# A change to a kernel

A Trainium2 kernel in raw Bass. Each change is traced through the code before it is run; then its result is given, and at the end why.

## The inputs

From the reference program:

~~~python
D_MODEL = 1024
BATCH = 1
SEQ = 1024
DEPTH = 1
DEC_BATCH = 8
DEC_SEQ = 8
PAST_LEN = 2048
PAGE_SIZE = 128
ATTN_HEADS = 8
HEAD_DIM = 64
ATTN_WIDTH = ATTN_HEADS * HEAD_DIM
N_KV_HEADS = 2
KV_GROUP = ATTN_HEADS // N_KV_HEADS
IDX_HEADS = 8
IDX_DIM = 64
INDEX_TOPK = 256
ROPE_THETA = 500000.0
Q_BLOCK = 128
CONV_CH = D_MODEL - ATTN_WIDTH
CONV_WIDTH = 31
D_FF = 4 * D_MODEL
RMS_EPS = 1e-6
LN_EPS = 1e-5
IN_SIZES = (ATTN_WIDTH, N_KV_HEADS * HEAD_DIM, N_KV_HEADS * HEAD_DIM,
            IDX_HEADS * IDX_DIM, IDX_DIM, IDX_HEADS, CONV_CH, CONV_CH)
D_IN = sum(IN_SIZES)
kernel_name = 'hymba_conformer_dsa_decoder_step'
_drawn_inputs = setup_inputs
def setup_inputs(seed: int = 0) -> dict:
    key = jax.random.key(seed)
    ks = jax.random.split(key, 24)
    n_pages = PAST_LEN // PAGE_SIZE
    n_used = DEC_BATCH * n_pages
    n_pool = n_used + n_used // 4
    nrm = jax.random.normal
    f32 = jnp.float32
    page_table = jax.random.permutation(ks[0], n_pool)[:n_used].reshape(DEC_BATCH, n_pages).astype(jnp.int32)
    return {
        'x_prompt': nrm(ks[1], (BATCH, SEQ, D_MODEL), f32),
        'x_sample': nrm(ks[2], (DEC_BATCH, DEC_SEQ, D_MODEL), f32),
        'cache_k': nrm(ks[3], (DEPTH, n_pool, PAGE_SIZE, N_KV_HEADS, HEAD_DIM), f32),
        'cache_v': nrm(ks[4], (DEPTH, n_pool, PAGE_SIZE, N_KV_HEADS, HEAD_DIM), f32),
        'cache_idx_k': nrm(ks[5], (DEPTH, n_pool, PAGE_SIZE, IDX_DIM), f32),
        'state_conv': 0.5 * nrm(ks[6], (DEPTH, DEC_BATCH, CONV_WIDTH - 1, CONV_CH), f32),
        'page_table': page_table,
        'norm_mix_pre': 1.0 + 0.05 * nrm(ks[7], (DEPTH, D_MODEL), f32),
        'w_in': nrm(ks[8], (DEPTH, D_MODEL, D_IN), f32) * D_MODEL ** -0.5,
        'conv_dw_w': nrm(ks[9], (DEPTH, CONV_WIDTH, CONV_CH), f32) * CONV_WIDTH ** -0.5,
        'conv_dw_b': 0.02 * nrm(ks[10], (DEPTH, CONV_CH), f32),
        'conv_ln_g': 1.0 + 0.05 * nrm(ks[11], (DEPTH, CONV_CH), f32),
        'conv_ln_b': 0.02 * nrm(ks[12], (DEPTH, CONV_CH), f32),
        'w_out': nrm(ks[13], (DEPTH, ATTN_WIDTH + CONV_CH, D_MODEL), f32) * (ATTN_WIDTH + CONV_CH) ** -0.5,
        'norm_mix_post': 1.0 + 0.05 * nrm(ks[14], (DEPTH, D_MODEL), f32),
        'norm_mlp_pre': 1.0 + 0.05 * nrm(ks[15], (DEPTH, D_MODEL), f32),
        'w_up': nrm(ks[16], (DEPTH, D_MODEL, D_FF), f32) * D_MODEL ** -0.5,
        'w_down': nrm(ks[17], (DEPTH, D_FF, D_MODEL), f32) * D_FF ** -0.5,
        'norm_mlp_post': 1.0 + 0.05 * nrm(ks[18], (DEPTH, D_MODEL), f32),
    }
def setup_inputs(seed=0):
    import zlib
    import numpy as np
    out = dict(_drawn_inputs(seed))
    spreads = {}
    factors = {'conv_ln_b': 3.777}
    for name, (base, spread) in spreads.items():
        noise = np.random.default_rng([zlib.crc32(name.encode()), seed]).standard_normal(out[name].shape)
        drawn = base * np.exp(spread * noise) if base else spread * noise
        out[name] = __import__('jax').numpy.asarray(drawn.astype(out[name].dtype))
    for name, factor in factors.items():
        out[name] = (out[name] * factor).astype(out[name].dtype)
    return out
~~~

## The kernel

This version passes the check below. Parts that the changes do not touch are left out, as marked.

~~~python
from contextlib import ExitStack
import numpy as np
import concourse.bass as bass
from concourse import mybir
F32 = mybir.dt.float32
BF16 = mybir.dt.bfloat16
U32 = mybir.dt.uint32
I32 = mybir.dt.int32
ALU = mybir.AluOpType
ACT = mybir.ActivationFunctionType
AX_X = mybir.AxisListType.X
P = 128
D = 1024
KC = D // P
SEQ = 1024
NB = 8
NT = 8
T = SEQ + NB * NT
RT = SEQ // P + 1
PAST = 2048
PAGE = 128
NPG = PAST // PAGE
RUN = PAST // P
KEYS = PAST + NT
HD = 64
NH = 8
NKV = 2
GRP = NH // NKV
TOPK = 256
CCH = 512
CC = CCH // P
CW = 31
HIST = CW - 1
# ... lines 34 to 41 left out
GRP_COLS = (512, HD + 2 * P + NH, 512)
GRP_OFF = (0, 512, 512 + GRP_COLS[1])
# ... lines 44 to 46 left out
TCH = ((0, 384), (384, 384), (768, T - 768))
# ... lines 48 to 58 left out
MK_OFF = [P * (i * (i + 1) // 2) for i in range(SEQ // P)]
# ... lines 60 to 67 stand in the diff
        ps = whole.enter_context(nc.psum_tensor("ps", [P, 8, 512], F32))
        bank = [ps[:, i, :] for i in range(8)]
        def sb_in(stack, name, shape, dt=F32):
            return stack.enter_context(nc.sbuf_tensor(name, shape, dt))
        def sem(name):
            return whole.enter_context(nc.semaphore(name))
        m = {}
        m["identf"] = sb_in(whole, "identf", [P, P])
        m["identb"] = sb_in(whole, "identb", [P, P], BF16)
        m["moT"] = sb_in(whole, "moT", [P, KC, T])
# ... lines 78 to 84 stand in the diff
            with ExitStack() as indexer:
                m["qi_even"] = sb_in(indexer, "qi_even", [P, NH // 2, T], F32R)
                m["qi_odd"] = sb_in(indexer, "qi_odd", [P, NH // 2, T], F32R)
                m["kiH"] = sb_in(indexer, "kiH", [P, T], F32R)
# ... lines 89 to 102 stand in the diff
                m["wring"] = sb_in(st, "wring", [P, 2, KC, 512])
# ... lines 104 to 111 left out
def phase_project(nc, st, sem, sb_in, ps, bank, m, a, out):
    identf, hT, wring, gvec, neghalf = m["identf"], m["hT"], m["wring"], m["gvec"], m["neghalf"]
# ... lines 114 to 148 left out
    s_w = [sem(f"p_w{i}") for i in range(2)]
# ... lines 150 to 153 left out
    s_tr = sem("p_tr")
    s_te = sem("p_te")
    s_z = sem("p_z")
    s_ze = sem("p_ze")
# ... lines 158 to 165 left out
    s_zero = sem("p_zero")
# ... lines 167 to 170 left out
    s_s = sem("p_s")
# ... lines 172 to 202 left out
    with nc.Block() as block:
# ... lines 204 to 438 left out
        def _(dve):
# ... lines 440 to 449 left out
            def take_t(u):
# ... lines 451 to 471 left out
                elif g == 1:
                    nc.vector.tensor_copy(kiH[0:HD, cols], src[0:HD, 0, :])
                    nc.vector.tensor_copy(kiH[HD:P, cols], src[0:HD, 0, :])
                    if i == RT - 1:
                        rows = src[0:HD, 0, :].rearrange("p (r b t) -> p r b t", b=2, t=NT)
# ... lines 477 to 501 left out
            for k, (i, h) in enumerate(steps):
# ... lines 503 to 506 left out
                if h == 0:
                    nc.vector.tensor_scalar(o, relus[:, k % 2, 0:n], w, None, ALU.mult).then_inc(s_acc, 1)
                else:
                    dve.wait_ge(s_acc, k)
                    nc.vector.scalar_tensor_tensor(out=o, in0=relus[:, k % 2, 0:n], scalar=w, in1=o,
                                                   op0=ALU.mult, op1=ALU.add).then_inc(s_acc, 1)
# ... lines 513 to 517 left out
            for c, (s, n) in enumerate(key_chunks(KEYS)):
                dve.wait_ge(s_sw, NPAIR * (c + 1))
                if s < PAST:
                    nc.vector.tensor_copy(scoresS[:, s:s + n], bank[c % 2][0:NB * NT, 0:n]).then_inc(s_se, 1)
# ... lines 522 to 556 stand in the diff
    cs = sb_in(st, "csq", [P, 2, RT, HALF])
# ... lines 558 to 578 left out
    s_w = [sem(f"s_w{i}") for i in range(3)]
# ... lines 580 to 587 stand in the diff
    s_cand = sem("s_cand")
# ... lines 589 to 593 left out
    s_tr = sem("s_tr")
    s_te = sem("s_te")
    s_tq = sem("s_tq")
    s_tqe = sem("s_tqe")
    s_z = sem("s_z")
    s_ze = sem("s_ze")
    s_ro = sem("s_ro")
    s_rot = sem("s_rot")
    s_u = sem("s_u")
    s_g = sem("s_g")
    s_um = sem("s_um")
    s_un = sem("s_un")
# ... lines 606 to 612 left out
    def shaped(j, x, s):
        x = x[0:sets[j][0], s]
        return x.rearrange("n (p r) -> n p r", r=RUN) if j == NSET - 1 and s.start == 0 else x
    CONSTS = 6
    BITS = 31
    uunits = [(n, c) for c in range(CC) for n in range(len(TCH))]
    behind = {}
# ... lines 620 to 627 stand in the diff
        def _(sp):
            wr = a["w_rows"].rearrange("(k p) n -> p k n", p=P)
            wu = a["w_u"].rearrange("(k p) n -> p k n", p=P)
            sp.dma_start(wring[:, 0, :, :], wu[:, :, 0:512]).then_inc(s_w[0], 16)
            for name, dst in (("bits", bits), ("allones", allones), ("start", start), ("goal", goal),
                              ("causal", causal), ("cs", cs)):
# ... lines 634 to 652 stand in the diff
            for q, (n, c) in enumerate(uunits):
# ... lines 654 to 669 stand in the diff
                x1, x2 = zz[:, :, 0:HALF], zz[:, :, HALF:ROT]
                cos = cs[0:n, 0, i, :].unsqueeze(1).broadcast_to([n, NH, HALF])
                sin = cs[0:n, 1, i, :].unsqueeze(1).broadcast_to([n, NH, HALF])
                t = [rt[0:n, i % 2, k, :].rearrange("p (h d) -> p h d", d=HALF) for k in range(4)]
                pool.wait_ge(s_ze, i + 1)
                if i >= 2:
                    pool.wait_ge(s_rot, i - 1)
                nc.gpsimd.tensor_tensor(t[0], x1, cos, ALU.mult).then_inc(s_ro, 1)
                nc.gpsimd.tensor_tensor(t[1], x2, sin, ALU.mult).then_inc(s_ro, 1)
                nc.gpsimd.tensor_tensor(t[2], x2, cos, ALU.mult).then_inc(s_ro, 1)
                nc.gpsimd.tensor_tensor(t[3], x1, sin, ALU.mult).then_inc(s_ro, 1)
                pool.wait_ge(s_ro, 5 * i + 4)
# ... lines 682 to 708 stand in the diff
                nc.scalar.activation(m["qT"][:, :, i * P:i * P + n],
                                     bank[i % 2].rearrange("p (c t) -> p c t", c=4)[:, :, 0:n], ACT.Copy,
                                     scale=SCALE).then_inc(s_tqe, 1)
            def take_q(i):
                n = rows_of(i)
                act.wait_ge(s_z, i + 1)
                if i >= 3:
                    act.wait_ge(s_tq, i - 2)
                nc.scalar.copy(z[0:n, i % 3, :], bank[2 + i % 6][0:n, 0:QC]).then_inc(s_ze, 1)
            def take_u(q):
                n, c = uunits[q]
                t0, w = TCH[n]
                wp = min(w, SEQ - t0)
                b0 = 2 + 2 * (q % 3)
                act.wait_ge(s_u, q + 1)
# ... lines 724 to 733 stand in the diff
                    n, sc, mk = sets[j]
# ... lines 735 to 737 left out
                if it == HIST_BIT:
# ... lines 739 to 744 left out
            act.wait_ge(s_tr, HEV + 1)
            nc.scalar.copy(tail[0:HIST, 0, :], bank[0][0:HIST, :]).then_inc(s_te, 1)
            act.wait_ge(s_tr, HEV + 2)
            nc.scalar.copy(tail[0:SROWS, 1, :], bank[1][0:SROWS, :]).then_inc(s_te, 1)
            for it in sorted(behind):
                if it >= BITS:
                    for q in behind[it]:
                        take_u(q)
            taken = [i for it, i in q_behind.items() if it < BITS]
            for i in range(RT + 3):
                if i < RT and i not in taken:
# ... lines 756 to 765 stand in the diff
                pe.wait_ge(s_h, 16)
                for e in range(HEV):
                    r = NB // HEV * HIST
# ... lines 769 to 772 left out
            def turn_q(i):
                n = rows_of(i)
                pe.wait_ge(s_rot, i + 1)
                if i >= 2:
                    pe.wait_ge(s_tqe, i - 1)
                for c in range(GRP):
                    last = nc.tensor.transpose(bank[i % 2][:, c * P:c * P + n], z[0:n, i % 3, c * P:(c + 1) * P],
                                               identf[0:n, 0:n])
                last.then_inc(s_tq, 1)
            for q, (n, c) in enumerate(uunits):
                t0, w = TCH[n]
                pe.wait_ge(s_w[c // 2], 16)
                if q >= 3:
                    pe.wait_ge(s_g, q - 2)
# ... lines 787 to 791 left out
                last.then_inc(s_u, 1)
                if q == 1:
                    turn_history()
            def turn_new_rows():
# ... lines 796 to 802 stand in the diff
                last.then_inc(s_tr, 1)
            pe.wait_ge(s_w[2], 16)
            for i in range(RT):
                n = rows_of(i)
                if i >= 6:
                    pe.wait_ge(s_ze, i - 5)
                else:
                    pe.wait_ge(s_g, len(uunits) - 2 + i // 2)
# ... lines 811 to 813 left out
                last.then_inc(s_z, 1)
                if i == 5:
                    turn_new_rows()
                    pe.wait_ge(s_te, HEV + 2)
                    turn_q(0)
# ... lines 819 to 826 stand in the diff
            for i in range(SEQ // P):
# ... lines 828 to 832 left out
            nc.vector.memset(flip[:].bitcast(F32), 0.0).then_inc(s_init, 1)
# ... lines 834 to 840 stand in the diff
                    n, sc, mk = sets[j]
                    last = nc.vector.tensor_scalar(mk, sc, against[0:n, j:j + 1].bitcast(F32), None, op, ALU.add,
# ... lines 843 to 848 left out
            dve.wait_ge(s_keep, 1)
# ... lines 850 to 865 stand in the diff
                dve.wait_ge(s_keep, 2 * it + 2)
                nc.vector.tensor_tensor(keep[:], keepf[:], bit, ALU.mult).then_inc(s_keep, 1)
                dve.wait_ge(s_keep, 2 * it + 3)
# ... lines 869 to 897 left out
            dve.wait_ge(s_cnt, counted[0])
# ... lines 899 to 904 stand in the diff
                if q >= 2:
                    dve.wait_ge(s_tadd, q - 1)
                for s, _, src in tie_parts(j):
                    last = nc.vector.tensor_scalar(shaped(j, tie[q % 2], s), src, thr[0:n, j:j + 1], None, ALU.is_equal)
# ... lines 909 to 913 left out
                nc.vector.scalar_tensor_tensor(out=tie[q % 2][0:n, 0:w], in0=order[0:n, 0:w], scalar=need[0:n, j:j + 1],
                                               in1=tie[q % 2][0:n, 0:w], op0=ALU.is_le, op1=ALU.mult).then_inc(s_t, 1)
                dve.wait_ge(s_t, 3 * q + 4)
                for s, dst, _ in tie_parts(j):
# ... lines 918 to 924 stand in the diff
    NPAIR = NB // 2
    NBLK = SEQ // P
# ... lines 927 to 932 left out
    vpage0 = sb_in(st, "vpage0", [P, 2, RUN * P])
# ... lines 934 to 936 left out
    probS = sb_in(st, "probS", [P, KEYS])
    late = sb_in(st, "late", [P, 2 * NKV * SEQ])
# ... lines 939 to 943 left out
    with ExitStack() as prompt:
        qS = sb_in(prompt, "qS", [P, 2, NKV, GRP, P], F32R)
# ... lines 946 to 952 stand in the diff
    NST = (NPG + 1) * P
# ... lines 954 to 961 stand in the diff
    s_vn = sem("a_vn")
    s_z = sem("a_z")
    s_bq = sem("a_bq")
    s_kp = [sem(f"a_kp{i}") for i in range(2)]
    s_vp = [sem(f"a_vp{i}") for i in range(2)]
    s_s = sem("a_s")
# ... lines 968 to 987 left out
    s_sn = sem("a_sn")
# ... lines 989 to 996 stand in the diff
    s_var = sem("a_var")
    s_ve = sem("a_ve")
    s_rs = sem("a_rs")
    s_dg = sem("a_dg")
# ... lines 1001 to 1005 left out
    NHD = len(heads)
# ... lines 1007 to 1019 left out
    with nc.Block() as block:
# ... lines 1021 to 1026 left out
        def _(pool):
            def load(cache, dst, b, s):
                pool.indirect_dma_start(out=dst, out_offset=None,
                                        in_=cache.rearrange("a (q r) c -> (a q) (r c)", r=RUN),
                                        in_offset=bass.IndirectOffsetOnAxis(ap=page_row[:, b:b + 1], axis=0)
                                        ).then_inc(s, 16)
            for kv in range(NKV):
                nc.gpsimd.memset(kL[(1 - kv) * HD:(2 - kv) * HD, kv, :].bitcast(F32), 0.0).then_inc(s_kz, 1)
            pool.wait_ge(s_kz, NKV)
# ... lines 1036 to 1043 stand in the diff
                r = rows_of(tiles[-1])
                if r < P:
                    nc.gpsimd.tensor_tensor(lnv[0:r, 1, tiles[-1]:tiles[-1] + 1], lnv[0:r, 0, tiles[-1]:tiles[-1] + 1],
                                            neghalf[0:r, :], ALU.pow)
                    tiles = tiles[:-1]
                cols = slice(tiles[0], tiles[-1] + 1)
                nc.gpsimd.tensor_tensor(lnv[:, 1, cols], lnv[:, 0, cols], neghalf[:].broadcast_to([P, len(tiles)]),
                                        ALU.pow).then_inc(s_rs, 1)
            def load_keys(pr):
# ... lines 1053 to 1071 stand in the diff
                    pool.wait_ge(s_so, k)
                    for b in (2 * k + 2, 2 * k + 3):
                        load(a["cache_v"], vpage[(k + 1) % 2][:, b % 2, :], b, s_vp[(k + 1) % 2])
# ... lines 1075 to 1079 left out
        def _(act):
            def take_turn(e):
                j, b0, nb = turns[e]
# ... lines 1083 to 1092 left out
            def query_high(r):
# ... lines 1094 to 1096 left out
                for kv in range(NKV):
                    rows = slice(kv * HD, (kv + 1) * HD)
# ... lines 1099 to 1130 left out
            def squares(n):
                t0, w = TCH[n]
# ... lines 1133 to 1135 left out
                nc.scalar.activation(sq[:, :, 0:w], conv[:, :, t0:t0 + w], ACT.Square).then_inc(s_sq, 1)
            def swish(n):
                t0, w = TCH[n]
                act.wait_ge(s_nm, n + 1)
                for c in range(CC):
# ... lines 1141 to 1145 left out
                    nc.scalar.activation(gate[:, q % CC, 0:w], y, ACT.Sigmoid, scale=g, bias=b)
                    nc.scalar.activation(y, y, ACT.Identity, scale=g, bias=b).then_inc(s_y, 1)
            def exponentials(k):
                act.wait_ge(s_sm, k + 1)
# ... lines 1150 to 1156 stand in the diff
            act.wait_ge(s_t, len(turns))
# ... lines 1158 to 1173 left out
        def _(pe):
# ... lines 1175 to 1187 left out
            def turn(j):
                pe.wait_ge(s_p, j + 1)
                for e in head_turns[j]:
                    _, b0, nb = turns[e]
# ... lines 1192 to 1270 left out
            def pair_values(pr):
                pe.wait_ge(s_se, SP_TURNS * (pr + 1))
                pe.wait_ge(s_vp[pr % 2], 16 * 2 * (pr // 2 + 1))
# ... lines 1274 to 1282 left out
                last.then_inc(s_so, 1)
# ... lines 1284 to 1291 stand in the diff
                for c in range(CC):
                    last = nc.tensor.matmul(ln_wide[:, 0:w], ones[:], conv[:, c, t0:t0 + w],
# ... lines 1294 to 1304 left out
            def spread_sigma(n):
                pe.wait_ge(s_dg, n + 1)
# ... lines 1307 to 1321 left out
            for k in range(NPAIR):
# ... lines 1323 to 1333 left out
                nc.tensor.transpose(bank[7][:, P:2 * P], aoS[:, k % 2, :], identf[:]).then_inc(s_sa, 1)
                if k + 2 < NPAIR:
                    turn_pages(k + 2, 1)
                if k >= 1:
                    pe.wait_ge(s_sf, 2 * (k + 1))
# ... lines 1339 to 1345 stand in the diff
            def place(r):
# ... lines 1347 to 1349 left out
                nc.vector.tensor_tensor(moT[:, 0:GRP, i * P:(i + 1) * P],
                                        bank[6 + r % 2].rearrange("p (g t) -> p g t", t=P),
                                        rwide[:].rearrange("p (g t) -> p g t", t=P), ALU.mult).then_inc(s_am, 1)
            def query_low(r):
                i = heads[r * NH][0]
                for kv in range(NKV):
                    rows, low = slice(kv * HD, (kv + 1) * HD), slice((1 - kv) * HD, (2 - kv) * HD)
                    dve.wait_ge(s_qh, NKV * r + kv + 1)
                    nc.vector.tensor_tensor(qS[low, r % 2, kv, :, :], qT[rows, :, i * P:(i + 1) * P],
                                            qS[rows, r % 2, kv, :, :], ALU.subtract).then_inc(s_ql, 1)
            dve.wait_ge(s_kz, NKV)
            query_low(0)
            for kv in range(NKV):
                rows = slice(kv * HD, (kv + 1) * HD)
                dve.wait_ge(s_kh, 2 * kv + 1)
                nc.vector.tensor_tensor(kL[rows, kv, :], kT[rows, 0:SEQ], kH[rows, kv, :],
                                        ALU.subtract).then_inc(s_kl, 1)
            for j in range(NHD + 6):
                if j < NHD:
                    i, g, kv = heads[j]
                    n = P * (i + 1)
                    dve.wait_ge(s_s, j + 1)
                    if j >= 4:
                        dve.wait_ge(s_p, j - 3)
                    nc.vector.tensor_reduce(mx[:, j % 4:j % 4 + 1],
                                            ps[:, 2 * (j % 2):2 * (j % 2) + 2, :].rearrange("p b n -> p (b n)")[:, 0:n],
# ... lines 1376 to 1382 stand in the diff
                    place(j // NH - 1)
            dve.wait_ge(s_z, 1)
            for kv in range(NKV):
                rows = slice(kv * HD, (kv + 1) * HD)
                nc.vector.tensor_copy(bq[rows, :, kv, :, :].rearrange("p b g t -> p g b t"),
                                      qT[rows, :, SEQ:T].rearrange("p g (b t) -> p g b t", t=NT)).then_inc(s_bq, 1)
            def normalise(n):
                t0, w = TCH[n]
                dve.wait_ge(s_bc, n + 1)
                nc.vector.tensor_tensor(conv[:, :, t0:t0 + w], conv[:, :, t0:t0 + w],
                                        ln_wide[:, 0:w].unsqueeze(1).broadcast_to([P, CC, w]),
                                        ALU.mult).then_inc(s_nm, 1)
            def centre(n):
                t0, w = TCH[n]
# ... lines 1397 to 1411 left out
            def on_diagonal(n):
# ... lines 1413 to 1419 left out
                last.then_inc(s_dg, 1)
            def swish_product(n):
                t0, w = TCH[n]
                for c in range(CC):
                    q = n * CC + c
                    dve.wait_ge(s_y, q + 1)
                    y = conv[:, c, t0:t0 + w]
                    nc.vector.tensor_tensor(y, y, gate[:, q % CC, 0:w], ALU.mult).then_inc(s_done, 1)
            def maximum(k):
                dve.wait_ge(s_ss, k + 1)
# ... lines 1430 to 1436 stand in the diff
                    dve.wait_ge(s_st, e + 1)
                    if q == 0 and k >= 1:
                        dve.wait_ge(s_so, k)
                    if e == 0:
                        dve.wait_ge(s_o, NHD // NKV)
# ... lines 1442 to 1459 left out
                for kv in range(NKV):
                    rows = slice(kv * HD, (kv + 1) * HD)
                    src = bank[7][rows, P:2 * P].rearrange("p (b k g t) -> p b k g t", b=2, k=NKV, g=GRP)
                    dst = moT[rows, 0:GRP, SEQ + 2 * k * NT:SEQ + 2 * (k + 1) * NT].rearrange(
# ... lines 1464 to 1470 left out
def phase_out_mlp(nc, st, sem, sb_in, ps, bank, m, a, out):
    identf, moT, gvec, neghalf = m["identf"], m["moT"], m["gvec"], m["neghalf"]
# ... lines 1473 to 1475 left out
    NTC = len(TCH)
    xhi = sb_in(st, "xhi", [P, KC, T], F32R)
    xlo = sb_in(st, "xlo", [P, KC, T], F32R)
# ... lines 1479 to 1497 left out
    s_g = sem("o_g")
# ... lines 1499 to 1502 left out
    s_mhi = sem("o_mhi")
# ... lines 1504 to 1534 left out
    UPS, DNS = FG * NTC, KC * NTC
# ... lines 1536 to 1541 stand in the diff
    def groups(eng, body):
# ... lines 1543 to 1553 left out
    with nc.Block() as block:
        @block.sync
        def _(sp):
            def load(n, par, src, w):
                if not (isinstance(n, int) and n < 2):
                    sp.wait_ge(s_wlo, n - 1)
                sp.dma_start(wraw[:, par, :].rearrange("p (k n) -> p k n", n=w), src).then_inc(s_raw[par], 16)
            wo = a["w_out"].rearrange("(k p) n -> p k n", p=P)
            up = a["w_up"].rearrange("(k p) n -> p k n", p=P)
# ... lines 1563 to 1586 left out
        def _(pool):
# ... lines 1588 to 1604 left out
            for s in range(RT + 1):
# ... lines 1606 to 1609 left out
                if s < RT:
# ... lines 1611 to 1613 left out
                    nc.gpsimd.tensor_tensor(x2[0:r, s, :], x2[0:r, s, :], y[0:r, s % 2, :], ALU.add).then_inc(s_x2, 1)
# ... lines 1615 to 1622 left out
        def _(act):
            def high(g, j, slot_of):
                before = j // 2 if g is None else (KC + j) // 2 + g * (UPG // 2)
                act.wait_ge(s_raw[j % 2], (before + 1) * 16)
                if slot_of:
# ... lines 1628 to 1634 stand in the diff
                high(None, n + 1, (None, n - 1) if n >= 1 else None)
                for c, (t0, w) in enumerate(TCH):
# ... lines 1637 to 1640 left out
                    nc.scalar.copy(acc[:, n, t0:t0 + w], bank[b % NBK][:, 0:w]).then_inc(s_oe, 1)
# ... lines 1642 to 1695 left out
        def _(pe):
# ... lines 1697 to 1739 left out
            def body(g, first, last_):
                for j in range(UPG):
# ... lines 1742 to 1747 left out
                    for q, c in outs:
                        t0, w = TCH[c]
# ... lines 1750 to 1775 left out
        @block.vector
# ... lines 1777 to 1783 stand in the diff
                if s < RT:
# ... lines 1785 to 1788 left out
                    nc.vector.scalar_tensor_tensor(out=y[0:r, s % 2, :], in0=both(s)[0:r, :],
                                                   scalar=stat[0:r, 0, 2, s:s + 1], in1=gpost[0:r, :], op0=ALU.mult,
                                                   op1=ALU.mult).then_inc(s_n, 1)
# ... lines 1792 to 1812 left out
            def body(g, first, last):
# ... lines 1814 to 1821 left out
                for b in range(DNS):
                    t0, w = TCH[b % NTC]
                    dve.wait_ge(s_dn, g * DNS + b + 1)
                    src, dst = bank[(UPS + b) % NBK][:, 0:w], acc[:, b // NTC, t0:t0 + w]
# ... lines 1826 to 1885 left out
    q, k, v, qi, ki, wi, ua, ub = np.split(w_in, np.cumsum([512, P, P, 512, HD, NH, CCH])[:7], axis=1)
# ... lines 1887 to 1924 left out
~~~

## The check

Each version is built for the chip and then run in the instruction-level simulator with its race detector on. The run must end, and the outputs must be finite and agree with the reference within bounds. A version can fail by a data race, a semaphore race, a deadlock, NaN or inf, wrong values, a read of memory that it has not written, or a refusal by the build. The simulator fills memory that was never written with NaN and refuses most reads of bytes that still belong to an earlier tile. The race detector takes semaphore waits and drains, with what follows from them, as order. Queue order serves between TensorE's matmuls and transposes, except in the row-tile case below; on another engine it does not order a compute instruction's write after an earlier compute instruction's read, whatever the distance. It also counts as data races, when nothing orders them, two engines on one PSUM bank and 32-partition quadrant, reads included; two matmuls from different row tiles of one tiling mode into one bank and quadrant; and two Pool instructions in which different Q7 cores both read or both write the same 16 partitions, the cores being counted from each operand's start partition. A wait on an engine's compute instruction covers its earlier compute instructions. Most reads of SBUF or PSUM bytes last written under another tensor's name are refused, padding included.

## Change 1, to the kernel above

~~~diff
--- before.py
+++ after.py
@@ -60,8 +60,16 @@
 MK_COLS = P * (SEQ // P) * (SEQ // P + 1) // 2
 ACT_SETS = (2, 5, 6)
 SIDE_PACE = 2.0
-DVE_CC = CC - 1
-CONV_PROMPT = (0, 0, 0, 0, 1, 1, 1, 2)
+PH = 8
+CG = P // PH
+NCG = CC * PH
+XP = (HIST + 2 + SEQ) // PH
+XS = (HIST + 2 + NT) // PH
+XT = XP + NB * XS
+XRUN = XT - XS + 1
+XO = T // PH
+STEPS = 5
+CONV_BANK = 3
 NSET = len(SEL_BLOCKS) + 1
 def build(nc, a, out):
     with ExitStack() as whole:
@@ -78,7 +86,6 @@
         m["gvec"] = sb_in(whole, "gvec", [P, 2 * KC + CC * 3])
         m["page_row"] = sb_in(whole, "page_row", [P, NB], I32)
         m["page_rep"] = sb_in(whole, "page_rep", [P, 2 * NB], I32)
-        m["dw"] = sb_in(whole, "dw", [P, CC, CW])
         m["neghalf"] = sb_in(whole, "neghalf", [P, 1])
         with ExitStack() as qkv:
             F32R = mybir.dt.float32r
@@ -89,14 +96,12 @@
                 m["kiL"] = sb_in(indexer, "kiL", [P, T], F32R)
             m["qT"] = sb_in(qkv, "qT", [P, GRP, T])
             m["mask"] = sb_in(qkv, "mask", [P, MK_COLS], BF16)
-            ubuf = sb_in(qkv, "ubuf", [P, CC * (HIST + SEQ) + CC * NB * (HIST + NT)])
+            m["up"] = sb_in(qkv, "up", [P, NCG, XT])
             m["kT"] = sb_in(qkv, "kT", [P, T])
             m["v"] = sb_in(qkv, "v", [P, RT, P])
             m["maskS"] = sb_in(qkv, "maskS", [NB * NT, KEYS], BF16)
             m["rep"] = sb_in(qkv, "rep", [NB * NT, NB // 2, P])
             m["repb"] = sb_in(qkv, "repb", [NB * NT, NB // 2, P], BF16)
-            m["u"] = ubuf[:, 0:CC * (HIST + SEQ)].rearrange("p (c t) -> p c t", c=CC)
-            m["us"] = ubuf[:, CC * (HIST + SEQ):].rearrange("p (c b t) -> p c b t", c=CC, b=NB)
             with ExitStack() as st:
                 m["hT"] = sb_in(st, "hT", [P, KC, T])
                 m["scoresS"] = sb_in(st, "scoresS", [NB * NT, KEYS])
@@ -522,35 +527,26 @@
                 else:
                     nc.vector.tensor_tensor(scoresS[:, s:s + n], bank[c % 2][0:NB * NT, 0:n], limS[:],
                                             ALU.min).then_inc(s_se, 1)
-def convolution(nc, m, s_cv):
-    conv, u, dw, gvec = m["moT"][:, CC:KC, :], m["u"], m["dw"], m["gvec"]
-    taps = [0]
-    def convolve(dve, n):
-        for k in range(taps[0], min(taps[0] + n, DVE_CC * CW)):
-            c, j = divmod(k, CW)
-            o, src = conv[:, c, 0:SEQ], u[:, c, j:j + SEQ]
-            if j == 0:
-                nc.vector.tensor_scalar(o, src, dw[:, c, 0:1], gvec[:, 2 * KC + c:2 * KC + c + 1],
-                                        ALU.mult, ALU.add).then_inc(s_cv, 1)
-            else:
-                dve.wait_ge(s_cv, k)
-                nc.vector.scalar_tensor_tensor(out=o, in0=src, scalar=dw[:, c, j:j + 1], in1=o,
-                                               op0=ALU.mult, op1=ALU.add).then_inc(s_cv, 1)
-            taps[0] = k + 1
-    return convolve
 def phase_select(nc, st, sem, sb_in, ps, bank, m, a, out):
     identf, hT, wring, gvec = m["identf"], m["hT"], m["wring"], m["gvec"]
     moT, mask, maskS, scoresS = m["moT"], m["mask"], m["maskS"], m["scoresS"]
-    u, us = m["u"], m["us"]
+    up = m["up"]
     scores = moT[:, 0:CC, :].rearrange("p c t -> p (c t)")
     conv = moT[:, CC:KC, :]
-    wq = sb_in(st, "wq", [P, KC, GRP_COLS[2]])
+    upr = conv.rearrange("p c t -> p (c t)")[:, 0:CC * PH * XP].rearrange("p (c s x) -> p c s x", c=CC, s=PH)
+    usm = sb_in(st, "usm", [P, CC, PH, NB * XS])
+    wq = wring[:, 0, :, :]
     SROWS = NB * NT
     QC = GRP_COLS[2]
-    gate = sb_in(st, "gate", [P, 2, 384])
+    stage = sb_in(st, "stage", [P, 3 * STEPS * P])
+    gate = stage[:, 0:768].rearrange("p (b t) -> p b t", b=2)
+    ua = stage[:, 768:1536].rearrange("p (b t) -> p b t", b=2)
+    wdiag = stage[:].rearrange("p (b n) -> p b n", b=3)
+    dwp = sb_in(st, "dwp", [P, NCG, STEPS * PH])
+    eye = sb_in(st, "eye", [P, CG])
+    ulast = sb_in(st, "ulast", [P, CC, HIST])
     unew = sb_in(st, "unew", [P, CC, SROWS])
     hist = sb_in(st, "hist", [NB * HIST // 2, 2, CCH])
-    tapS = sb_in(st, "tapS", [P, CC, NB, NT])
     tail = hist
     z = sb_in(st, "zq", [P, 3, QC])
     rt = sb_in(st, "rtq", [P, 2, 4, NH * HALF])
@@ -580,8 +576,13 @@
     s_h = sem("s_h")
     s_ho = sem("s_ho")
     s_dw = sem("s_dw")
-    s_cv = m["s_cv"] = sem("s_cv")
-    s_cs = sem("s_cs")
+    s_zero = sem("s_zero")
+    s_eye = sem("s_eye")
+    s_in = [sem(f"s_in{i}") for i in range(2)]
+    s_dg = sem("s_dg")
+    s_cg = sem("s_cg")
+    s_ce = sem("s_ce")
+    s_co = [sem(f"s_co{i}") for i in range(2)]
     s_init = sem("s_init")
     s_cnt = sem("s_cnt")
     s_acnt = sem("s_acnt")
@@ -620,8 +621,9 @@
     for q in range(len(uunits)):
         behind.setdefault(int((q + 1) * SIDE_PACE) + 1, []).append(q)
     q_behind = {int(len(uunits) * SIDE_PACE + 1.4 * (i + 1)) + 1: i for i in range(3)}
-    FIRST_TAP = int(len(TCH) * SIDE_PACE) + 3
     HIST_BIT = 4
+    NCB = -(-NCG // CONV_BANK)
+    conv_groups = lambda k: range(CONV_BANK * k, min(CONV_BANK * (k + 1), NCG))
     HEV = 2
     with nc.Block() as block:
         @block.sync
@@ -634,19 +636,45 @@
                 sp.dma_start(dst[:], a[name]).then_inc(s_c, 16)
             sp.dma_start(wring[:, 1, :, :], wu[:, :, 512:1024]).then_inc(s_w[1], 16)
             sp.dma_start(hist[:], a["state_conv"].rearrange("(s r) c -> r s c", s=2)).then_inc(s_h, 16)
-            sp.dma_start(m["dw"][:], a["dw"]).then_inc(s_dw, 16)
-            sp.dma_start(wq[:], wr[:, :, GRP_OFF[2]:]).then_inc(s_w[2], 16)
+            sp.wait_ge(s_u, len(uunits) // 2)
+            sp.dma_start(wq, wr[:, :, GRP_OFF[2]:]).then_inc(s_w[2], 16)
+            sp.wait_ge(s_zero, 3)
+            for s in range(PH):
+                y0 = PH + 1 - s
+                for q in range(PH):
+                    sp.dma_start(dwp[s * CG:(s + 1) * CG, q * CC:(q + 1) * CC, y0:y0 + CW],
+                                 a["dw"][q * CG:(q + 1) * CG, :, :]).then_inc(s_dw, 16)
             st_rows = a["state_conv"].rearrange("(b r) c -> b r c", b=NB)
             sp.dma_start(out["conv_s"][:, 0:HIST - NT, :], st_rows[:, NT:HIST, :]).then_inc(s_ho, 16)
+            sp.wait_ge(s_um, len(uunits))
+            sp.wait_ge(s_un, 1)
+            sp.wait_ge(s_te, HEV)
+            for q in range(PH):
+                for s in range(PH):
+                    rows, groups = slice(s * CG, (s + 1) * CG), slice(q * CC, (q + 1) * CC)
+                    sp.dma_start(up[rows, groups, 0:XP], upr[q * CG:(q + 1) * CG, :, s, :]).then_inc(s_in[q // 4], 16)
+                    sp.dma_start(up[rows, groups, XP:XT], usm[q * CG:(q + 1) * CG, :, s, :]).then_inc(s_in[q // 4], 16)
             sp.wait_ge(s_te, HEV + 1)
             sp.dma_start(out["conv_p"], tail[0:HIST, 0, :]).then_inc(s_ho, 16)
             sp.wait_ge(s_te, HEV + 2)
             for b in range(NB):
                 sp.dma_start(out["conv_s"][b, HIST - NT:HIST, :], tail[b * NT:(b + 1) * NT, 1, :]).then_inc(s_ho, 16)
+            for i in range(2):
+                sp.wait_ge(s_in[i], 16 * 8 * PH)
+            for q in range(PH):
+                sp.wait_ge(s_ce, -(-CC * (q + 1) // CONV_BANK))
+                for r in range(PH):
+                    o = PH - 1 - r
+                    sp.dma_start(conv[q * CG:(q + 1) * CG, :, o * XO:(o + 1) * XO],
+                                 up[r * CG:(r + 1) * CG, q * CC:(q + 1) * CC, 0:XO]).then_inc(s_co[q // 4], 16)
             sp.wait_ge(s_ho, 16 * (2 + NB))
+            for i in range(2):
+                sp.wait_ge(s_co[i], 16 * 4 * PH)
         @block.gpsimd
         def _(pool):
-            nc.gpsimd.memset(u[:, :, 0:HIST], 0.0)
+            nc.gpsimd.memset(usm[:], 0.0).then_inc(s_zero, 1)
+            nc.gpsimd.memset(upr[:, :, :, 0:(HIST + 2) // PH], 0.0).then_inc(s_zero, 1)
+            nc.gpsimd.memset(dwp[:], 0.0).then_inc(s_zero, 1)
             nc.gpsimd.tensor_copy(m["repb"][:], m["rep"][:])
             nc.gpsimd.tensor_copy(m["identb"][:], identf[:])
             pool.wait_ge(s_c, 16 * CONSTS)
@@ -654,16 +682,32 @@
                 t0, w = TCH[n]
                 pool.wait_ge(s_g, q + 1)
                 wp = min(w, SEQ - t0)
-                o = u[:, c, HIST + t0:HIST + t0 + wp]
-                last = nc.gpsimd.tensor_tensor(o, o, gate[:, q % 2, 0:wp], ALU.mult)
+                x0 = (HIST + 2 + t0) // PH
+                o = upr[:, c, :, x0:x0 + wp // PH].rearrange("p s x -> p x s")
+                last = nc.gpsimd.tensor_tensor(o, ua[:, q % 2, 0:wp].rearrange("p (x s) -> p x s", s=PH),
+                                               gate[:, q % 2, 0:wp].rearrange("p (x s) -> p x s", s=PH), ALU.mult)
                 if wp < w:
-                    o = unew[:, c, :]
-                    last = nc.gpsimd.tensor_tensor(o, o, gate[:, q % 2, wp:w], ALU.mult)
+                    nc.gpsimd.tensor_tensor(ulast[:, c, :], ua[:, q % 2, wp - HIST:wp], gate[:, q % 2, wp - HIST:wp],
+                                            ALU.mult)
+                    last = nc.gpsimd.tensor_tensor(unew[:, c, :], ua[:, q % 2, wp:w], gate[:, q % 2, wp:w], ALU.mult)
                 last.then_inc(s_um, 1)
             pool.wait_ge(s_um, len(uunits))
             for c in range(CC):
-                last = nc.gpsimd.tensor_copy(us[:, c, :, HIST:HIST + NT], unew[:, c, :].rearrange("p (b t) -> p b t", t=NT))
+                last = nc.gpsimd.tensor_copy(
+                    usm[:, c, :, :].rearrange("p s (b x) -> p b s x", x=XS)[:, :, :, XS - 1],
+                    unew[:, c, :].rearrange("p (b t) -> p b t", t=NT))
             last.then_inc(s_un, 1)
+            def diagonal(g):
+                if g >= 3:
+                    pool.wait_ge(s_cg, g - 2)
+                nc.gpsimd.tensor_tensor(wdiag[:, g % 3, :].rearrange("p (y c) -> p y c", c=CG),
+                                        eye[:].unsqueeze(1).broadcast_to([P, STEPS * PH, CG]),
+                                        dwp[:, g, :].unsqueeze(2).broadcast_to([P, STEPS * PH, CG]),
+                                        ALU.mult).then_inc(s_dg, 1)
+            pool.wait_ge(s_eye, 1)
+            pool.wait_ge(s_dw, 16 * PH * PH)
+            for g in range(3):
+                diagonal(g)
             for i in range(RT):
                 n = rows_of(i)
                 zz = z[0:n, i % 3, :].rearrange("p (h d) -> p h d", d=HD)
@@ -682,27 +726,21 @@
                 nc.gpsimd.tensor_tensor(x1, t[0], t[1], ALU.subtract).then_inc(s_ro, 1)
                 pool.wait_ge(s_ro, 5 * i + 5)
                 nc.gpsimd.tensor_tensor(x2, t[2], t[3], ALU.add).then_inc(s_rot, 1)
-            pool.wait_ge(s_dw, 16)
-            pool.wait_ge(s_te, HEV)
-            pool.wait_ge(s_un, 1)
-            o = conv[:, :, SEQ:T].rearrange("p c (b t) -> p c b t", t=NT)
-            spread4 = lambda x: x.unsqueeze(2).unsqueeze(3).broadcast_to([P, CC, NB, NT])
-            for j in range(CW):
-                if j >= 1:
-                    pool.wait_ge(s_cs, 2 * j)
-                nc.gpsimd.tensor_tensor(tapS[:], us[:, :, :, j:j + NT], spread4(m["dw"][:, :, j]),
-                                        ALU.mult).then_inc(s_cs, 1)
-                pool.wait_ge(s_cs, 2 * j + 1)
-                nc.gpsimd.tensor_tensor(o, tapS[:], spread4(gvec[:, 2 * KC:2 * KC + CC]) if j == 0 else o,
-                                        ALU.add).then_inc(s_cs, 1)
+            for g in range(3, NCG):
+                diagonal(g)
         @block.scalar
         def _(act):
             def take_history(e):
                 act.wait_ge(s_tr, e + 1)
+                act.wait_ge(s_zero, 1)
                 hb = NB // HEV
-                nc.scalar.copy(us[:, :, e * hb:(e + 1) * hb, 0:HIST],
-                               bank[e].rearrange("p (c r) -> p c r", c=CC)[:, :, 0:hb * HIST].rearrange(
-                                   "p c (b r) -> p c b r", b=hb)).then_inc(s_te, 1)
+                src = bank[e].rearrange("p (c r) -> p c r", c=CC)[:, :, 0:hb * HIST].rearrange("p c (b r) -> p c b r", b=hb)
+                dst = usm[:, :, :, e * hb * XS:(e + 1) * hb * XS].rearrange("p c s (b x) -> p c b x s", x=XS)
+                nc.scalar.copy(dst[:, :, :, 0, 2:PH], src[:, :, :, 0:PH - 2])
+                for c in range(CC):
+                    last = nc.scalar.copy(dst[:, c, :, 1:XS - 1, :],
+                                          src[:, c, :, PH - 2:HIST].rearrange("p b (x s) -> p b x s", s=PH))
+                last.then_inc(s_te, 1)
             def take_turn(i):
                 n = rows_of(i)
                 act.wait_ge(s_tq, i + 1)
@@ -724,10 +762,14 @@
                 if q >= 2:
                     act.wait_ge(s_um, q - 1)
                 nc.scalar.activation(gate[:, q % 2, 0:w], bank[b0 + 1][:, 0:w], ACT.Sigmoid)
-                last = nc.scalar.copy(u[:, c, HIST + t0:HIST + t0 + wp], bank[b0][:, 0:wp])
-                if wp < w:
-                    last = nc.scalar.copy(unew[:, c, :], bank[b0][:, wp:w])
-                last.then_inc(s_g, 1)
+                nc.scalar.copy(ua[:, q % 2, 0:w], bank[b0][:, 0:w]).then_inc(s_g, 1)
+            def take_conv(k):
+                g0, ng = conv_groups(k).start, len(conv_groups(k))
+                act.wait_ge(s_cg, g0 + ng)
+                src = bank[2 + (RT + k) % 6][:, 0:CONV_BANK * XRUN].rearrange("p (g x) -> p g x", x=XRUN)[:, 0:ng, :]
+                nc.scalar.copy(up[:, g0:g0 + ng, 0:SEQ // PH], src[:, :, 0:SEQ // PH])
+                late = src[:, :, SEQ // PH:].rearrange("p g (b x) -> p g b x", x=XS)[:, :, :, XS - 1]
+                nc.scalar.copy(up[:, g0:g0 + ng, SEQ // PH:XO], late).then_inc(s_ce, 1)
             for it in range(BITS):
                 act.wait_ge(s_cand, it + 1)
                 for j in ACT_SETS:
@@ -756,10 +798,14 @@
                     take_q(i)
                 if i >= 3:
                     take_turn(i - 3)
+            for k in range(NCB - 3):
+                take_conv(k)
             for q, j in enumerate(TIE_ORDER):
                 act.wait_ge(s_tadd, q + 1)
                 mk = sets[j][2]
                 nc.scalar.activation(mk, mk, ACT.Copy, scale=BIG, bias=-BIG)
+            for k in range(NCB - 3, NCB):
+                take_conv(k)
         @block.tensor
         def _(pe):
             def turn_history():
@@ -796,7 +842,7 @@
                 pe.wait_ge(s_um, len(uunits))
                 pe.wait_ge(s_te, HEV)
                 for c in range(CC):
-                    last = nc.tensor.transpose(bank[0][0:HIST, c * P:(c + 1) * P], u[:, c, SEQ:SEQ + HIST], identf[:])
+                    last = nc.tensor.transpose(bank[0][0:HIST, c * P:(c + 1) * P], ulast[:, c, :], identf[:])
                 last.then_inc(s_tr, 1)
                 for c in range(CC):
                     last = nc.tensor.transpose(bank[1][0:SROWS, c * P:(c + 1) * P], unew[:, c, :], identf[:])
@@ -819,8 +865,23 @@
                     turn_q(1)
                 if i >= 5:
                     turn_q(i - 3)
-            for i in range(RT - 3, RT):
-                turn_q(i)
+            def conv_bank(k):
+                if k < 6:
+                    pe.wait_ge(s_ze, RT + k - 5)
+                else:
+                    pe.wait_ge(s_ce, k - 5)
+                for g in conv_groups(k):
+                    pe.wait_ge(s_in[g // CC // 4], 16 * 8 * PH)
+                    pe.wait_ge(s_dg, g + 1)
+                    o = bank[2 + (RT + k) % 6][:, (g % CONV_BANK) * XRUN:(g % CONV_BANK + 1) * XRUN]
+                    for j in range(STEPS):
+                        last = nc.tensor.matmul(o, wdiag[:, g % 3, j * P:(j + 1) * P], up[:, g, j:j + XRUN],
+                                                start=(j == 0), stop=(j == STEPS - 1))
+                    last.then_inc(s_cg, 1)
+            for k in range(NCB):
+                conv_bank(k)
+                if k < 3:
+                    turn_q(RT - 3 + k)
         @block.vector
         def _(dve):
             dve.wait_ge(s_c, 16 * CONSTS)
@@ -834,7 +895,7 @@
             nc.vector.memset(count[:], 0.0).then_inc(s_init, 1)
             nc.vector.tensor_copy(v[:], start[:, 0, :]).then_inc(s_init, 1)
             dve.wait_ge(s_init, 4)
-            convolve = m["convolve"] = convolution(nc, m, s_cv)
+            nc.vector.tensor_reduce(eye[:], identf[:].rearrange("p (s c) -> p c s", c=CG), AX_X, ALU.add).then_inc(s_eye, 1)
             counted = [0]
             def count_all(which, against, op):
                 for j in which:
@@ -850,16 +911,11 @@
             nc.vector.copy_predicated(v[:], keep[:], start[:, 1, :])
             nc.vector.copy_predicated(flip[:], keep[:], allones[:]).then_inc(s_v, 1)
             for it in range(BITS):
-                if it == FIRST_TAP:
-                    dve.wait_ge(s_dw, 16)
-                    dve.wait_ge(s_um, len(TCH))
                 dve.wait_ge(s_v, it + 1)
                 bit = bits[:, it:it + 1].broadcast_to([P, NSET])
                 nc.vector.tensor_tensor(cand[:], v[:], bit, ALU.bitwise_xor).then_inc(s_cand, 1)
                 dve.wait_ge(s_cand, it + 1)
                 count_all(dve_sets, cand, ALU.is_ge)
-                if it >= FIRST_TAP:
-                    convolve(dve, 1)
                 dve.wait_ge(s_cnt, it + 2)
                 dve.wait_ge(s_acnt, it + 1)
                 nc.vector.tensor_tensor(keepf[:], count[:], goal[:], ALU.is_ge).then_inc(s_keep, 1)
@@ -899,6 +955,7 @@
             nc.vector.tensor_scalar(need[:], count[:], -1.0, float(TOPK), ALU.mult, ALU.add).then_inc(s_t, 1)
             dve.wait_ge(s_t, 1)
             dve.wait_ge(s_u, len(uunits))
+            dve.wait_ge(s_z, RT)
             for q, j in enumerate(TIE_ORDER):
                 n, sc, mk = sets[j]
                 w = sc.shape[1]
@@ -918,7 +975,7 @@
                     last = nc.vector.tensor_tensor(dst, dst, shaped(j, tie[q % 2], s), ALU.add)
                 last.then_inc(s_tadd, 1)
 def phase_attend(nc, st, sem, sb_in, ps, bank, m, a, out):
-    gvec, neghalf, u, dw, s_cv = m["gvec"], m["neghalf"], m["u"], m["dw"], m["s_cv"]
+    gvec, neghalf = m["gvec"], m["neghalf"]
     conv = m["moT"][:, CC:KC, :]
     identf, identb, moT, mask, maskS = m["identf"], m["identb"], m["moT"], m["mask"], m["maskS"]
     qT, kT, v, repb = m["qT"], m["kT"], m["v"], m["repb"]
@@ -946,7 +1003,8 @@
         kH = sb_in(prompt, "kH", [P, NKV, SEQ], F32R)
         kL = sb_in(prompt, "kL", [P, NKV, SEQ], F32R)
     with ExitStack() as sample:
-        vpage1 = sb_in(sample, "vpage1", [P, 2, RUN * P])
+        sq = sb_in(sample, "sq", [P, CC, 384])
+    vpage1 = m["up"][:].rearrange("p g x -> p (g x)")[:, 0:2 * RUN * P].rearrange("p (b n) -> p b n", b=2)
     vpage = [vpage0, vpage1]
     prob = kpT[:].rearrange("p s n -> p (s n)")[:, 0:3 * SEQ].rearrange("p (s n) -> p s n", s=3)
     probT = late[:].rearrange("p (s k b t) -> p s k b t", s=2, k=NKV, b=NBLK)
@@ -954,8 +1012,6 @@
     probST = late[:, 0:NST].rearrange("p (j t) -> p j t", t=P)
     gate = late[:, NST:NST + CC * 384].rearrange("p (c t) -> p c t", c=CC)
     spread = late[:, NST + CC * 384:NST + CC * 384 + 3 * P].rearrange("p (q t) -> p q t", t=P)
-    product = probS[:, 0:SEQ]
-    sq = u[:, :, 0:384]
     ln_wide = bank[7][:, 0:384]
     ln_var = bank[7][:, 384:384 + RT]
     s_c = sem("a_c")
@@ -989,8 +1045,7 @@
     s_sa = sem("a_sa")
     s_sx = sem("a_sx")
     s_sf = sem("a_sf")
-    s_cp = sem("a_cp")
-    s_ca = sem("a_ca")
+    s_cb = sem("a_cb")
     s_sum = sem("a_sum")
     s_cen = sem("a_cen")
     s_sq = sem("a_sq")
@@ -1036,8 +1091,8 @@
             nc.gpsimd.memset(bq[:], 0.0).then_inc(s_z, 1)
             for b in range(2):
                 load(a["cache_k"], kpage[:, b, :], b, s_kp[b])
-            for b in range(2):
-                load(a["cache_v"], vpage0[:, b, :], b, s_vp[0])
+            for b in range(4):
+                load(a["cache_v"], vpage[b // 2][:, b % 2, :], b, s_vp[b // 2])
             def inverse_sigma(n):
                 pool.wait_ge(s_ve, n + 1)
                 tiles = ln_tiles[n]
@@ -1053,19 +1108,6 @@
                 for b in (2 * pr, 2 * pr + 1):
                     pool.wait_ge(s_kt, NPG // 4 * (b - 1))
                     load(a["cache_k"], kpage[:, b % 2, :], b, s_kp[b % 2])
-            c = CC - 1
-            o = conv[:, c, 0:SEQ]
-            nc.gpsimd.tensor_scalar(o, u[:, c, 0:SEQ], dw[:, c, 0:1], gvec[:, 2 * KC + c:2 * KC + c + 1],
-                                    ALU.mult, ALU.add).then_inc(s_ca, 1)
-            for j in range(1, CW):
-                pool.wait_ge(s_ca, j)
-                nc.gpsimd.tensor_scalar(product, u[:, c, j:j + SEQ], dw[:, c, j:j + 1], 0.0,
-                                        ALU.mult, ALU.add).then_inc(s_cp, 1)
-                pool.wait_ge(s_cp, j)
-                nc.gpsimd.tensor_tensor(o, o, product, ALU.add).then_inc(s_ca, 1)
-            pool.wait_ge(s_s, NHD)
-            for b in (2, 3):
-                load(a["cache_v"], vpage1[:, b % 2, :], b, s_vp[1])
             load_keys(1)
             for k in range(NPAIR):
                 if 1 <= k < NPAIR - 1:
@@ -1150,7 +1192,6 @@
                 if k >= 1:
                     act.wait_ge(s_st, SP_TURNS * k)
                 else:
-                    act.wait_ge(s_ca, CW)
                     act.wait_ge(s_e, len(turns))
                 nc.scalar.activation(probS[:], ps[:, 0:5, :].rearrange("p b n -> p (b n)")[:, 0:KEYS], ACT.Exp,
                                      bias=sm[:, 0, k:k + 1], accum_out=sm[:, 1, k:k + 1]).then_inc(s_sp, 1)
@@ -1284,8 +1325,7 @@
             def channel_sums(n):
                 t0, w = TCH[n]
                 pe.wait_ge(s_c, 16)
-                pe.wait_ge(s_cv, DVE_CC * CW)
-                pe.wait_ge(s_ca, CW)
+                pe.wait_ge(s_cb, CC)
                 pe.wait_ge(s_sf, 2 * (n + 1))
                 if n >= 1:
                     pe.wait_ge(s_nm, n)
@@ -1339,7 +1379,6 @@
                     spread_sigma(k - 1)
         @block.vector
         def _(dve):
-            convolve = m["convolve"]
             def invert(r):
                 dve.wait_ge(s_p, NH * (r + 1))
                 nc.vector.reciprocal(rinv[:, r % 2, :], rsum[:, r % 2, :]).then_inc(s_ri, 1)
@@ -1376,7 +1415,10 @@
                                             AX_X, ALU.max, negate=True).then_inc(s_m, 1)
                     if j % NH == 3 and j // NH + 1 < NBLK:
                         query_low(j // NH + 1)
-                    convolve(dve, CONV_PROMPT[i])
+                    if NH <= j < NH + CC:
+                        c = j - NH
+                        nc.vector.tensor_scalar(conv[:, c, :], conv[:, c, :], gvec[:, 2 * KC + c:2 * KC + c + 1], None,
+                                                ALU.add).then_inc(s_cb, 1)
                 if j >= 8 and j % NH == 0:
                     invert(j // NH - 1)
                 if j >= 12 and j % NH == 4:
@@ -1430,7 +1472,6 @@
                 nc.vector.tensor_reduce(sm[:, 0, k:k + 1], ps[:, 0:5, :].rearrange("p b n -> p (b n)")[:, 0:KEYS],
                                         AX_X, ALU.max, negate=True).then_inc(s_sm, 1)
             maximum(0)
-            convolve(dve, DVE_CC * CW)
             for k in range(NPAIR):
                 for q in range(SP_TURNS):
                     e = SP_TURNS * k + q
@@ -1536,6 +1577,10 @@
     UPG = 2 * FG
     NBK = 6
     assert OB % NBK == 0 and (UPS + DNS) % NBK == 0 and KC * FG * P * P // P == FG * D
+    def in_time(x, t0, w):
+        return x[:, CC:KC, t0:t0 + w].rearrange("p c (x o) -> p c x o", o=PH)
+    def by_phase(t0, w):
+        return moT[:, CC:KC, :].rearrange("p c (o x) -> p c x o", o=PH)[:, :, t0 // PH:(t0 + w) // PH, :]
     def both(i):
         b = 2 * (i % 3)
         return ps[:, b:b + 2, :].rearrange("p b n -> p (b n)")
@@ -1628,7 +1673,8 @@
                     unit_used(act, *slot_of)
                 nc.scalar.copy(whi[:, j % 2, :], wraw[:, j % 2, :]).then_inc(s_whi, 1)
             for c, (t0, w) in enumerate(TCH):
-                nc.scalar.copy(xhi[:, :, t0:t0 + w], moT[:, :, t0:t0 + w]).then_inc(s_mhi, 1)
+                nc.scalar.copy(xhi[:, 0:CC, t0:t0 + w], moT[:, 0:CC, t0:t0 + w])
+                nc.scalar.copy(in_time(xhi, t0, w), by_phase(t0, w)).then_inc(s_mhi, 1)
                 if c == 0:
                     high(None, 0, None)
             for n in range(KC):
@@ -1777,7 +1823,9 @@
         def _(dve):
             for c, (t0, w) in enumerate(TCH):
                 dve.wait_ge(s_mhi, c + 1)
-                nc.vector.tensor_tensor(xlo[:, :, t0:t0 + w], moT[:, :, t0:t0 + w], xhi[:, :, t0:t0 + w],
+                nc.vector.tensor_tensor(xlo[:, 0:CC, t0:t0 + w], moT[:, 0:CC, t0:t0 + w], xhi[:, 0:CC, t0:t0 + w],
+                                        ALU.subtract)
+                nc.vector.tensor_tensor(in_time(xlo, t0, w), by_phase(t0, w), in_time(xhi, t0, w),
                                         ALU.subtract).then_inc(s_mlo, 1)
             dve.wait_ge(s_g, 16)
             for s in range(RT + 2):
~~~

### Trace

1. The hunks in order.
- Constants: PH=8, CG=16, NCG=32, XP=1056/8=132, XS=40/8=5, XT=132+40=172, XRUN=168, XO=136, STEPS=5, CONV_BANK=3.
- build: `dw` goes, `ubuf` becomes `up` [128,32,172].
- phase_select allocations: `upr` lies in the conv half of `moT`; `wq` becomes `wring[:,0]`; `stage` holds `gate`, `ua` and `wdiag`; new `usm`, `dwp`, `eye`, `ulast`; `tapS` goes.
- Semaphores: s_zero, s_eye, s_in, s_dg, s_cg, s_ce, s_co come; s_cv, s_cs, s_cp, s_ca go.
- sync: 64 dw loads, 128 regroup DMAs, 64 write-backs.
- gpsimd: memsets, gated product, diagonals. scalar: history scatter, `take_conv`. tensor: `conv_bank` in banks 2 to 7. vector: `eye`, a wait on s_z.
- phase_attend: `vpage1` in `up`, `sq` over the prompt's storage, bias add with s_cb. phase_out_mlp: a permuted read of conv.

2. Space. `upr` needs 4·8·132=4224 of conv's 4·1088=4352 elements. In phase_select, `usm` 5120, `dwp` 5120, `stage` 7680 instead of 3072, `ulast` 480, `eye` 64 and `up` +288 add 15,680 bytes. `wq` 16,384, `tapS` 1024 and `dw` 496 leave. The phase shrinks. In phase_attend `sq` (6144) replaces `vpage1` (16,384).

3. Is the convolution arithmetic right? Padded position is 8x+s, and prompt token t sits at 32+t. Partition (s,c) of `dwp` has tap k at y=k+9-s; s=7 occupies y 2..32, s=0 y 9..39, inside 40. `wdiag` step j, column (yr,c) holds y=8j+yr, so k=8j+yr-9+s. The operand `up[:, g, j:j+XRUN]` supplies position 8(x'+j)+s. Position minus k is 8x'+9-yr, and the reference needs t+2, so t=8x'+7-yr. The write-back uses `o = PH - 1 - r`. It matches. `eye` sums identf over s, giving 1 where p%16==c.

4. Samples: history h belongs at 2+h. `dst[:, :, :, 0, 2:PH]` takes h 0..5; x 1..3 take h 6..29, 24=3·8; new tokens go to x=4. Output column is 132+5b, and `late` picks 128+5b+4. The last is 167, inside 168; j=4 reads up to 172, inside XT. `ulast` takes 226:256 of the third chunk, tokens 994..1023. The operands have at most three free dimensions.

5. Can `wq` overwrite live weights? `sp.wait_ge(s_u, len(uunits) // 2)` means six units; units 0..5 are c=0,1 and use slot 0 (`s_w[c // 2]`). DVE's tie work, which already waited for s_u, now has `dve.wait_ge(s_z, RT)`, after the last q matmul. The lines defining `tie` are left out.

6. `stage`: does `wdiag` land on live `gate` or `ua`? The pool passes `pool.wait_ge(s_um, len(uunits))` before its diagonals, so its reads are done; ACT's writes were waited for through s_g. For reuse, `pool.wait_ge(s_cg, g - 2)` at g=3 waits for group 0, at g=31 for group 28, the previous holder of the slot. ACT's reuse of `ua` has s_um q-1.

7. `usm`: the memset increments s_zero first; `act.wait_ge(s_zero, 1)` precedes the scatter. The pool's copy to x=4 touches other elements than ACT, and its own memset is covered by the s_um wait. The regroup DMAs wait s_um 12, s_un 1 and s_te 2, covering pool and ACT writers.

8. DMA counts. s_dw: 64·16=1024, waited in full. Each s_in: 4 q × 8 s × 2=64 DMAs, 1024=16·8·PH. Each s_co: 32 DMAs, 512=16·4·PH. Every such wait wants the full total, so the unordered completion of DMAs, which the Trainium skill's DMA page warns of, does no harm. s_ho: 1+1+8=10, as waited.

9. PSUM. `bank[2 + (RT + k) % 6]`: k=0 is bank 5, last used by i=3; the wait is s_ze 4. k=5 is bank 4, used by i=8; the wait is 9. k=6 returns to bank 5 with s_ce 1; k=10 with s_ce 5. 3·168=504 columns fit 512. Three groups in a bank each use start, but they run one after another to completion. The Trainium skill's PSUM page says first_mm clears bits, not data, so the finished neighbours survive. ACT reads only after s_cg g0+ng.

10. Does `take_conv` overwrite `up` early? It writes groups g0.. after PE has finished them; other groups are untouched. Write-back for q waits ceil(4(q+1)/3): q=0 wants 2 (groups 0..3 end in bank 1), q=7 wants 11. The destination overlays `upr`, but both s_in totals are awaited first.

11. Deadlock? PE after the q loop has done turn_q 0..5. conv_bank(0) needs s_dg 3, issued before the pool's rotations. conv_bank(1) needs diagonal(3), after rotation 8, which needs take_q(8), which needs s_tq 6: available. turn_q(6) needs s_tqe 5 and s_rot 7: available. take_turn(8) needs conv_bank(2), which needs s_ze 6 and diagonals 6..8, in turn s_cg 6 at most: no s_ce. ACT's first eight take_conv then release banks; PE's last needs s_ce 5, so the last three, behind ties, hold nobody but sync. The DVE ties need s_z 9, produced before any take_conv. Sync's early stop at s_u 6 needs only weights and history already issued above it. No cycle.

12. Attend. `up[:, 0:4096]` receives pages 2 and 3 at the start; its last readers are the write-backs, awaited by s_co. The removed `pool.wait_ge(s_s, NHD)` protected the old prompt overlay, no longer used by `vpage1`. load_keys keeps its s_kt wait. `sq` now lies on prompt storage: its writer follows the centring, which follows channel_sums, behind s_sf; PE's prompt reads are earlier on that engine. The removed s_ca wait in exponentials guarded `product` in probS, which is gone.

13. Bias: conv c is updated at j=8..11, each with s_cb; `pe.wait_ge(s_cb, CC)` covers all. Normalisation acts per column, so the phase order (o,x) is harmless until `by_phase`: column o·136+x goes to token 8x+o, samples at x=128+b. TCH offsets 384 and 768 divide by 8. xhi and xlo use the same mapping, and the increment sits on the second instruction, covering the first.

14. Semaphore total: select gains nine and loses two, attend loses two and gains one: six more. Whether that stays under the 256 on the core, of which some are reserved, cannot be formed, as many definitions are left out.

15. No fault was found. The riskiest new access is the write-back of `up` into `conv` over `upr`, closed by `sp.wait_ge(s_in[i], 16 * 8 * PH)` and the s_ce wait. The remaining doubt is the left-out aliases of `tie` and the semaphore total. The forecast is that the version will pass.

Verdict before the run: it passes the check (chance of passing: 77 in 100).

### Result

The version passed the check.

## Why change 1 passed

A near version failed with a data race:

~~~text
RaceCondition: Single-core race (core 0)
WRITE(usm) without proper synchronization with prior op WRITE(usm) which is Pool instruction #136, but this WRITE is only synchronized with Pool instructions through #135.
Prior Instruction I-2066 :  PL Memset out=[dt.float32@usm_set:[[1280, 128], [1, 1280]]] mode=Const constant=0  update:S[s_zero]++1
Current Instruction I-2286 : ACT TensorCopy wait:S[s_tr]>=1 out=[dt.float32@usm_set+80:[[1280, 128], [320, 4], [5, 4], [40, 6]]] in=[dt.float32@ps_set:[[4096, 128], [128, 4], [30, 4], [1, 6]]] 
~~~

From that version to this one:

~~~diff
--- before.py
+++ after.py
@@ -733,4 +733,5 @@
             def take_history(e):
                 act.wait_ge(s_tr, e + 1)
+                act.wait_ge(s_zero, 1)
                 hb = NB // HEV
                 src = bank[e].rearrange("p (c r) -> p c r", c=CC)[:, :, 0:hb * HIST].rearrange("p c (b r) -> p c b r", b=hb)
~~~

The place where order could most easily have broken is `usm`, a new buffer that two engines fill. Pool clears it with `nc.gpsimd.memset(usm[:], 0.0).then_inc(s_zero, 1)`, and ACT then scatters the history into it in `take_history`. The line that orders them is `act.wait_ge(s_zero, 1)`.

The near version differs only by lacking that line, and its message names the pair outright. Prior is the Pool Memset I-2066, whose update is `S[s_zero]++1`. Current is the ACT TensorCopy I-2286, which waits only on `S[s_tr]>=1`. Its output offset 80 is s=2 at a stride of 40, with six values of s, which is `dst[:, :, :, 0, 2:PH]` for e=0. The message says ACT was synchronised with Pool through #135, while the memset is #136.

`s_tr` comes from PE's transposes of `hist`, behind `pe.wait_ge(s_h, 16)`, a DMA. Nothing printed on that path passes through this memset. The Trainium skill's overview page supplies the rule: engines run independently and are ordered only through semaphores. If the memset landed late it would replace history by zeros; that harm on a chip was not run. The other writer of `usm`, Pool's copy of `unew`, touches only x=4, while ACT touches x=0 to 3.

The trace in hindsight. The forecast was right. Step 7 decided it: it names the `s_zero` increment on the memset and `act.wait_ge(s_zero, 1)` before the scatter, the very pair of the near version's message. Step 15 ranked the write-back into `conv` as riskiest instead; its closing lines hold.

Step 11 is false in one clause: the stop at s_u 6 "needs only weights and history". Unit 5 also waits `pe.wait_ge(s_g, q - 2)`, that is s_g 3, and ACT's unit 2 behind it waits `act.wait_ge(s_um, q - 1)`, s_um 1, from Pool. There is still no cycle.

Steps 5 and 12 rested partly on left-out lines, the definition of `tie` and the waits of the squares. The pass settles those in the simulator, and the semaphore total of step 14.

To carry over. When a change has one engine clear a new buffer and another engine fill parts of it, check that the filler waits on something that covers the clear, such as the clear's own semaphore or that of a later compute instruction of the clearing engine, since a wait on the source data's producer need not cover the clear.
